# Transformer layer with windowed attention, gated linear attention and gated feed-forward

A Trainium2 kernel in raw Bass for eight cores, and a series of changes to it. Each change is traced through the code, then its result is given.

Each of eight cores processes 2048 tokens of one batch entry in two halves of 1024: norm1, the projections of w_in, windowed attention (att_blocks), gated linear attention (gla_head and chain_pair), w_out with norm2, the FFN, and a final norm. Weights stream through four wsl slots: issue_load() fills slot i % RING and take() hands the slots out in the same order, with nothing comparing the two counters. Python generators in chain_q, side_q and par are advanced by tick(), so the order in which operations are recorded depends on how many ticks have passed. Sched.op keys reads and writes by 256-byte SBUF cells, PSUM banks, weight slots or names and makes an operation depend on earlier recorded writers and readers. Many buffers share bytes above M0, so correctness rests on the recorded order being the intended one.

## The inputs

The reference program's inputs, by name, type and shape, before any split over the cores:

~~~text
x: float32 [8, 2048, 2048]
norm1_w: float32 [1, 2048]
w_in: float32 [1, 2048, 12816]
gla_gate_w2: float32 [1, 16, 1024]
gla_gate_b: float32 [1, 1024]
attn_sinks: float32 [1, 32]
gla_norm_w: float32 [1, 512]
w_out: float32 [1, 2048, 2048]
norm2_w: float32 [1, 2048]
w_ffn_gate: float32 [1, 2048, 5632]
w_ffn_up: float32 [1, 2048, 5632]
w_ffn_down: float32 [1, 5632, 2048]
final_norm_w: float32 [2048]
~~~

## The kernel

This version passes the check below. Parts that the changes do not touch are left out, as marked.

~~~python
import numpy as np
import concourse.bass as bass
import concourse.mybir as mybir
from collections import deque
from concourse.bass_utils import run_bass_kernel_spmd
F32 = mybir.dt.float32
BF16 = mybir.dt.bfloat16
AF = mybir.ActivationFunctionType
ALU = mybir.AluOpType
D = 2048
T = 2048
HT = 1024
NTL = HT // 128
KC = D // 128
FF = 5632
HC = FF // 128
DIN = 12816
O_AQ, O_AK, O_AV, O_GQ, O_GK, O_GV, O_GLR, O_GR, O_GA, O_GB = (
    0, 2048, 2304, 2560, 3584, 4608, 6656, 6672, 8720, 10768)
EPS = 1e-6
NEG = -30000.0
KB = 1024
CELL = 256
RING = 4
PIECES = (15, 15, 14)
ENGS = ("pe", "act", "dve", "pool", "sp")
class Op:
    __slots__ = ("eng", "fn", "deps", "chan", "inc", "signal", "count", "is_dma", "seq")
class Sched:
    def __init__(self, nc):
        self.nc = nc
        self.streams = {e: [] for e in ENGS}
        self.last_w = {}
        self.readers = {}
        self.chan_ops = {}
        self.final_waits = []
    def op(self, eng, fn, reads=(), writes=(), dma=False, chan=None):
        o = Op()
        o.eng = eng
        o.fn = fn
        o.is_dma = dma
        o.inc = 16 if dma else 1
        o.chan = ("dma", chan) if dma else eng
        o.signal = bool(dma)
        o.count = None
        best = {}
        def add(d):
            if (not d.is_dma) and (not dma) and d.eng == eng and eng == "pe":
                return
            b = best.get(d.chan)
            if b is None or d.seq > b.seq:
                best[d.chan] = d
        for r in reads:
            w = self.last_w.get(r)
            if w is not None:
                add(w)
            if isinstance(r, tuple) and r[0] == "ps":
                for rd in self.readers.get(r, {}).values():
                    if rd.eng != eng:
                        add(rd)
        for r in writes:
            w = self.last_w.get(r)
            if w is not None:
                add(w)
            for rd in self.readers.get(r, {}).values():
                add(rd)
        o.deps = list(best.values())
        lst = self.chan_ops.setdefault(o.chan, [])
        o.seq = len(lst)
        lst.append(o)
        wset = set(writes)
        for r in wset:
            self.last_w[r] = o
            self.readers[r] = {}
        for r in reads:
            if r not in wset:
                self.readers.setdefault(r, {})[o.chan] = o
        self.streams[eng].append(o)
        return o
    def finalize_on(self, eng, ops):
        self.final_waits.append((eng, list(ops)))
    def emit(self):
# ... lines 83 to 92 left out
        for chan, ops in self.chan_ops.items():
# ... lines 94 to 100 left out
            if any_sig:
                sems[chan] = nc.alloc_semaphore(name="sm%d" % nsem)
# ... lines 103 to 107 left out
        with nc.Block() as block:
            for e in ENGS:
                stream = self.streams[e]
                fin = finals.get(e, [])
                if not stream and not fin:
                    continue
                def body(engine, stream=stream, fin=fin):
# ... lines 115 to 160 left out
    def f(self, c0, c1):
        b0 = self.off + c0 * self.es
        b1 = self.off + c1 * self.es
        return list(range(b0 // CELL, (b1 + CELL - 1) // CELL))
    @property
    def all(self):
        return self.f(0, self.n)
def build_nc():
    nc = bass.Bass("TRN2", target_bir_lowering=False)
    S = Sched(nc)
    def din(name, shape):
        return nc.dram_tensor(name, list(shape), F32, kind="ExternalInput").ap()
    x = din("x", [T, D])
    w_in = din("w_in", [D, DIN])
    w_out = din("w_out", [D, D])
    w_g = din("w_g", [D, FF])
    w_u = din("w_u", [D, FF])
    w_d = din("w_d", [FF, D])
    n1 = din("n1", [128, KC])
    n2 = din("n2", [128, D])
    sink_l = din("sink_l", [128, 32])
    fnw = din("fnw", [128, D])
    gnw = din("gnw", [128, 512])
    w2r = din("w2r", [96, 1024])
    w2m_d = din("w2m", [128, 4])
    gb_d = din("gb", [128, 8])
    cst = din("cst", [128, 4, 128])
    out = nc.dram_tensor("out", [T, D], F32, kind="ExternalOutput").ap()
    hd = nc.dram_tensor("hd", [T, D], F32, kind="Internal").ap()
    w2d = nc.dram_tensor("w2d", [96, 1024], BF16, kind="Internal").ap()
    sd = nc.dram_tensor("sd", [4, 128, 1024], F32, kind="Internal").ap()
    w_in_v = w_in.rearrange("(k p) c -> p k c", p=128)
    w_out_v = w_out.rearrange("(k p) c -> p k c", p=128)
    w_g_v = w_g.rearrange("(k p) c -> p k c", p=128)
    w_u_v = w_u.rearrange("(k p) c -> p k c", p=128)
    w_d_v = w_d.rearrange("(k p) c -> p k c", p=128)
    TOTAL = 212736
    base = (nc.sbuf_base + 63) // 64 * 64
    cur = [0]
    seen = {}
    def alloc(name, shape, dt, at=None):
        seen[name] = seen.get(name, 0) + 1
        nm = "%s%d" % (name, seen[name])
        if at is None:
            at = cur[0]
            b = Buf(nc, nm, base, at, shape, dt)
            cur[0] = (b.end + CELL - 1) // CELL * CELL
        else:
            b = Buf(nc, nm, base, at, shape, dt)
        assert b.end <= TOTAL, (shape, at, b.end)
        return b
    identb = alloc("identb", [128], BF16)
    nw = alloc("nw", [KC], F32, at=256)
    sink = alloc("sink", [32], F32, at=384)
    pconst = alloc("pconst", [2], F32, at=512)
    gbias = alloc("gbias", [8], F32, at=544)
    w2m = alloc("w2m", [4], F32, at=576)
    cur[0] = 768
    stat = alloc("stat", [64], F32)
    ssb = alloc("ssb", [64], F32)
    kprev = alloc("kprev", [4, 128], BF16)
    vprev = alloc("vprev", [4, 64], BF16)
    tri = alloc("tri", [128], BF16)
    trip = alloc("trip", [128], BF16)
    triq = alloc("triq", [128], BF16)
    wsl = [alloc("wsl", [KC, 512], BF16) for _ in range(RING)]
    X = alloc("X", [KC, HT], BF16)
    mT = alloc("mT", [KC, HT], BF16)
    M0 = cur[0]
    MSZ = TOTAL - M0
    assert MSZ >= 75 * KB + 512, MSZ
    ffT = alloc("ffT", [HC, HT], BF16, at=mT.off)
    yX = alloc("yX", [4, D], F32, at=X.off)
    W0 = M0 + 56 * KB
    assert ffT.end <= W0
    c = M0
    kT = [alloc("kT", [HT], BF16, at=M0 + o_ * KB) for o_ in (44, 46, 36, 38)]
    vT = alloc("vT", [NTL, 256], BF16, at=c + 8 * KB)
    a_sel = alloc("a_sel", [8, 128], F32, at=c + 12 * KB)
    a_P = [alloc("a_P", [8, 128], BF16, at=c + (16 + 2 * j) * KB) for j in range(2)]
    a_q = [alloc("a_q", [4, 512], BF16, at=M0 + 40 * KB), alloc("a_q", [4, 512], BF16, at=c + 20 * KB)]
    a_sg = [alloc("a_sg", [4, 512], BF16, at=c + 32 * KB), alloc("a_sg", [4, 512], BF16, at=c + 24 * KB)]
    a_tmp = [alloc("a_tmp", [512], F32, at=c + (28 + 2 * j) * KB) for j in range(2)]
    a_pc = alloc("a_pc", [8, 128], BF16, at=c)
    a_pp = alloc("a_pp", [8, 128], BF16, at=c + 2 * KB)
    a_sm = [alloc("a_sm", [2, 8], F32, at=c + 4 * KB + 256 * j) for j in range(4)]
    a_sd = [alloc("a_sd", [5, 8], F32, at=c + 5 * KB + 256 * j) for j in range(4)]
    nsink = alloc("nsink", [32], F32, at=c + 6 * KB)
    Sst = [alloc("Sst", [2, 512], F32, at=c + 4 * KB * j) for j in range(2)]
    Sbf = [alloc("Sbf", [2, 512], BF16, at=c + 8 * KB + 2 * KB * j) for j in range(2)]
    g_v = [alloc("g_v", [512], BF16, at=c + (12 + j) * KB) for j in range(4)]
    g_rs = [alloc("g_rs", [512], BF16, at=c + (16 + j) * KB) for j in range(4)]
    g_tmp = [alloc("g_tmp", [512], F32, at=c + (20 + 2 * j) * KB) for j in range(2)]
    g_S2 = [alloc("g_S2", [512], F32, at=c + (24 + 2 * j) * KB) for j in range(2)]
    g_G = [alloc("g_G", [512], BF16, at=c + (28 + j) * KB) for j in range(2)]
    g_ktok = [alloc("g_ktok", [256], BF16, at=c + 30 * KB + 512 * j) for j in range(2)]
    g_attm = [alloc("g_attm", [128], BF16, at=c + 31 * KB + 256 * j) for j in range(2)]
    g_sc = [alloc("g_sc", [3, 2, 8], F32, at=M0 + 75 * KB + 256 * j) for j in range(2)]
    qd = alloc("qd", [2, HT], BF16, at=M0 + 40 * KB)
    ki = alloc("ki", [2, HT], BF16, at=M0 + 44 * KB)
    eg = alloc("eg", [2, 512], F32, at=M0 + 48 * KB)
    ei = alloc("ei", [2, 512], F32, at=M0 + 52 * KB)
    gm_ = alloc("gm_", [2, 512], F32, at=M0 + 56 * KB)
    gl_ = alloc("gl_", [2, 512], F32, at=M0 + 60 * KB)
    w2S = alloc("w2S", [HT], BF16, at=M0 + 64 * KB)
    glrS = alloc("glrS", [HT], BF16, at=M0 + 66 * KB)
    gst = [alloc("gst", [96], BF16, at=M0 + 68 * KB + 256 * j) for j in range(4)]
    gr = [alloc("gr", [2, 64], F32, at=M0 + 69 * KB + 512 * j) for j in range(4)]
    wt = [alloc("wt", [HT], F32, at=M0 + 48 * KB + 4 * KB * j) for j in range(2)]
    wp = [alloc("wp", [HT], BF16, at=M0 + 56 * KB + 2 * KB * j) for j in range(3)]
    gnws = alloc("gnws", [512], F32, at=M0 + 72 * KB)
    scanm = alloc("scanm", [512], BF16, at=M0 + 74 * KB)
    hboff = [48, 52, 32, 36, 40, 44, 24, 28]
    hb = [alloc("hb", [D], BF16, at=M0 + o_ * KB) for o_ in hboff]
    hsl = [alloc("hsl", [512], F32, at=W0 + 3 * KB + 2 * KB * j) for j in range(4)]
    hw = [alloc("hw", [512], F32, at=W0 + 3 * KB + 2 * KB * j) for j in range(8)]
    silu = [alloc("silu", [512], BF16, at=W0 + KB * j) for j in range(3)]
    xnr = [alloc("xnr", [D], BF16, at=W0 + 11 * KB + 4 * KB * j) for j in range(2)]
    n2b = alloc("n2b", [D], F32, at=M0 + 12 * KB)
    fnw_sb = alloc("fnw_sb", [D], F32, at=W0 + 11 * KB)
    xn0 = [alloc("xn0", [D], BF16, at=M0 + o_ * KB) for o_ in (0, 4, 12, 16, 20, 24, 28, 32)]
    ps = [nc.alloc_psum_tensor("ps%d" % i, [128, 512], F32) for i in range(3)]
    psS = nc.alloc_psum_tensor("psS", [128, 4, 512], F32)
    ps += [psS[:, i, :] for i in range(4)]
    ps.append(nc.alloc_psum_tensor("ps7", [128, 512], F32))
    pools = {"m": [0, 1, 2], "s": [3, 4, 5, 6, 7]}
    pix = {"m": 0, "s": 0}
    def bank(p):
        lst = pools[p]
        b = lst[pix[p] % len(lst)]
        pix[p] += 1
        return b
    def trview(b):
        return ps[b][:, 0:256].bitcast(BF16).rearrange("p (a b) -> p a b", a=4)
    stc = [0]
    def scol():
        j = stc[0] % 64
        stc[0] += 1
        return stat.ap[:, j:j + 1], [("st", j)]
    wlist = []
    WQ = {"issued": 0, "used": 0}
    def wkeys(slot, part, nparts):
        return [("w", slot, q) for q in range(4) if q % nparts == part]
    def issue_load():
        i = WQ["issued"]
        if i >= len(wlist):
            return
        slot = i % RING
        parts = wlist[i]
        for p, (dst_fn, src) in enumerate(parts):
            S.op("pool", (lambda e, dst_fn=dst_fn, src=src, slot=slot: e.dma_start(out=dst_fn(wsl[slot].ap), in_=src)),
                 writes=wkeys(slot, p, len(parts)), dma=True, chan=("w", slot, p))
        WQ["issued"] = i + 1
    def take():
        i = WQ["used"]
        WQ["used"] = i + 1
        return i % RING
    def full(w_, src, c0, n=512):
        return [((lambda d, n=n: d[:, :, 0:n]), src[:, :, c0:c0 + n])]
    def wres(slot):
        return [("w", slot, q) for q in range(4)]
    def mm(mms, reads, writes):
        def fn(e):
            ins = None
            for (o_, l_, r_, s0, s1) in mms:
                ins = e.matmul(o_, lhsT=l_, rhs=r_, start=s0, stop=s1)
            return ins
        return S.op("pe", fn, reads=reads, writes=writes)
    def act(out_ap, in_ap, func, reads, writes, **kw):
        S.op("act", lambda e: e.activation(out=out_ap, in_=in_ap, func=func, **kw), reads=reads, writes=writes)
    def tt(eng, out_ap, a, b, op, reads, writes):
        S.op(eng, lambda e: e.tensor_tensor(out=out_ap, in0=a, in1=b, op=op), reads=reads, writes=writes)
    def stt(out_ap, a, sc, b, op0, op1, reads, writes):
        S.op("dve", lambda e: e.scalar_tensor_tensor(out=out_ap, in0=a, scalar=sc, in1=b, op0=op0, op1=op1),
             reads=reads, writes=writes)
    def ts(eng, out_ap, a, s1, s2, op0, op1, reads, writes):
        if s2 is None:
            S.op(eng, lambda e: e.tensor_scalar(out=out_ap, in0=a, scalar1=s1, scalar2=None, op0=op0), reads=reads,
                 writes=writes)
        else:
            S.op(eng, lambda e: e.tensor_scalar(out=out_ap, in0=a, scalar1=s1, scalar2=s2, op0=op0, op1=op1),
                 reads=reads, writes=writes)
    def copy(eng, out_ap, in_ap, reads, writes):
        if eng == "act":
            S.op("act", lambda e: e.copy(out=out_ap, in_=in_ap), reads=reads, writes=writes)
        else:
            S.op(eng, lambda e: e.tensor_copy(out=out_ap, in_=in_ap), reads=reads, writes=writes)
    def memset(eng, ap, v, writes):
        S.op(eng, lambda e: e.memset(ap, v), writes=writes)
    def spdma(out_ap, in_ap, reads, writes, chan):
        return S.op("sp", lambda e: e.dma_start(out=out_ap, in_=in_ap), reads=reads, writes=writes, dma=True, chan=chan)
    def rstd_pool(ss_ap, ss_k, n, f=1.0):
        t_ap, t_k = scol()
        ts("pool", t_ap, ss_ap, f / n, f * EPS, ALU.mult, ALU.add, ss_k, t_k)
        r_ap, r_k = scol()
        tt("pool", r_ap, t_ap, pconst.ap[:, 0:1], ALU.pow, t_k + ["pconst"], r_k)
        return r_ap, r_k
    chain_q = deque()
    side_q = deque()
    def step(q):
        while q:
            try:
                next(q[0])
                return
            except StopIteration:
                q.popleft()
    par = []
    def tick():
        step(chain_q)
        step(side_q)
        for gen in list(par):
            try:
                next(gen)
            except StopIteration:
                par.remove(gen)
    def drain_par():
        while par:
            for gen in list(par):
                try:
                    next(gen)
                except StopIteration:
                    par.remove(gen)
    def spaced(gen):
        for _ in gen:
            yield
            yield
    def sleep(n):
        for _ in range(n):
            yield
    def drain(q):
        while q:
            for _ in q.popleft():
                pass
    cst_tmp = alloc("cst_tmp", [4, 128], F32, at=W0)
    memset("dve", pconst.ap, -0.5, ["pconst"])
    act(ssb.ap[:, 0:1], pconst.ap[:, 0:1], AF.Square, ["pconst"], [("ss", 0, 0)])
# ... lines 397 to 428 left out
    def xk(t):
        return X.k(0, KC, t * 128, (t + 1) * 128)
    XTB = [sum([xk(t) for t in range(tb * 4, tb * 4 + 4)], []) for tb in range(2)]
# ... lines 432 to 435 left out
            def tr(e, q=q, tv=tv):
                ins = None
                for j in range(4):
                    k = q * 4 + j
                    ins = e.transpose(out=tv[:, j, :], in_=src[:, k * 128:(k + 1) * 128], identity=identb.ap)
                return ins
# ... lines 442 to 445 left out
    def xbar(src, src_k, t):
        S.op("sp", lambda e: e.dma_start_transpose(out=X.ap[:, :, t * 128:(t + 1) * 128], in_=src), reads=src_k,
             writes=xk(t), dma=True, chan=("xb", t))
    def norm1_load(half, t, buf):
        r0 = half * HT + t * 128
        S.op("pool", lambda e: e.dma_start(out=buf.ap, in_=x[r0:r0 + 128, :]), writes=buf.all, dma=True,
             chan=("xn", buf.off))
    def norm1_tile(half, t, buf):
        ss, ssk = scol()
        S.op("act", lambda e: e.activation(out=X.ap[:, :, t * 128:(t + 1) * 128],
                                           in_=buf.ap.rearrange("p (a b) -> p a b", a=KC), func=AF.Square,
                                           accum_out=ss), reads=buf.all, writes=xk(t) + ssk)
        r, rk = rstd_pool(ss, ssk, D)
        yield
        ts("dve", buf.ap, buf.ap, r, None, ALU.mult, None, buf.all + rk, buf.all)
        yield
        transposes(buf.ap, buf.all, t)
        yield
    def grp_feat(slot, c0, m, tb, evac):
        b = bank("m")
        mm([(ps[b][0:m, :], wsl[slot].ap[:, k, c0:c0 + m], X.ap[:, k, tb * 512:(tb + 1) * 512], k == 0, k == KC - 1)
            for k in range(KC)], wres(slot) + XTB[tb], [("ps", b)])
        evac(b)
    def grp_tok(slot, c0, n, t, evac):
        b = bank("m")
        mm([(ps[b][:, 0:n], X.ap[:, k, t * 128:(t + 1) * 128], wsl[slot].ap[:, k, c0:c0 + n], k == 0, k == KC - 1)
            for k in range(KC)], wres(slot) + xk(t), [("ps", b)])
        evac(b)
# ... lines 474 to 503 left out
    def v_group(t, vslot):
        def evv(b):
            st_, r_ = gst[t % 4], gr[t % 4]
            z, r1 = r_.ap[:, 0, 0:16], r_.ap[:, 1, 0:16]
            zk, rk = r_.k(0, 1), r_.k(1, 2)
            copy("act", z, ps[b][:, 256:272], [("ps", b)], zk)
            copy("act", vT.ap[:, t, :], ps[b][:, 0:256], [("ps", b)], vT.k(t, t + 1))
            copy("pool", st_.ap[:, 0:48].rearrange("p (a b) -> p a b", a=3), z.unsqueeze(1).to_broadcast([128, 3, 16]),
                 zk, st_.all)
            tt("pool", r1, z, st_.ap[:, 0:16], ALU.subtract, zk + st_.all, rk)
            copy("pool", st_.ap[:, 48:80].rearrange("p (a b) -> p a b", a=2), r1.unsqueeze(1).to_broadcast([128, 2, 16]),
                 rk, st_.all)
            tt("pool", z, r1, st_.ap[:, 48:64], ALU.subtract, rk + st_.all, zk)
            copy("pool", st_.ap[:, 80:96], z, zk, st_.all)
            par.append(glr_tr(t))
        grp_tok(vslot, 0, 272, t, evv)
        tick()
    def k_groups(tb, slot):
        for kp in range(2):
            def evk(b, kp=kp):
                for a in range(2):
                    for dst in range(2):
                        kk = kp * 2 + a
                        copy("act" if dst else "dve",
                             kT[kk].ap[dst * 64:dst * 64 + 64, tb * 512:(tb + 1) * 512],
                             ps[b][a * 64:a * 64 + 64, :], [("ps", b)], kT[kk].f(tb * 512, (tb + 1) * 512))
            grp_feat(slot, kp * 128, 128, tb, evk)
            tick()
    def proj_unit(u, slots, half):
# ... lines 533 to 535 left out
        for pr in range(4):
            def evq(b, pr=pr):
                copy("act", aq.ap[:, pr, :], ps[b][:, :], [("ps", b)], aq.k(pr, pr + 1))
            grp_feat(slots[0], pr * 128, 128, tb, evq)
            if pr == 3 and tb == 1:
                issue_load()
            tick()
        for pr in range(4):
            def evg(b, pr=pr):
                tmp = a_tmp[pr % 2]
                act(tmp.ap, ps[b][:, :], AF.Tanh, [("ps", b)], tmp.all, scale=0.5)
                ts("pool", asg.ap[:, pr, :], tmp.ap, 0.5, 0.5, ALU.mult, ALU.add, tmp.all, asg.k(pr, pr + 1))
            grp_feat(slots[1], pr * 128, 128, tb, evg)
            if pr == 3 and tb == 1:
                issue_load()
            if u == (0, 0) and pr == 0:
                chain_q.append(att_blocks(half))
            tick()
    def vap(kvh, gblk):
        if gblk < 0:
            return vprev.ap[:, kvh, :], vprev.all
        return vT.ap[:, gblk, kvh * 64:(kvh + 1) * 64], vT.k(gblk, gblk + 1)
    SB = [("ps", 3 + i) for i in range(4)]
    sview = psS[:, :, :].rearrange("p b (c k) -> p (b c) k", c=2)
    def att_blocks(half):
        blocks = [(kvh, tb, n) for kvh in range(4) for tb in range(2) for n in range(4)]
        def scores(i):
            kvh, tb, n = blocks[i]
            aq = a_q[tb]
            gb = tb * 4 + n
            first = half == 0 and gb == 0
            qk = aq.k(0, 4, n * 128, (n + 1) * 128)
            l, rd = [], list(qk)
# ... lines 569 to 601 left out
        def exps(i):
            sm, sd_ = a_sm[i % 4], a_sd[i % 4]
            P = a_P[i % 2]
# ... lines 605 to 618 left out
        def trans(i):
            kvh, tb, n = blocks[i]
            P = a_P[i % 2]
            def tr(e):
                ins = None
                for h in range(8):
                    ins = e.transpose(out=tp[:, h, :], in_=P.ap[:, h, :], identity=identb.ap)
                return ins
            S.op("pe", tr, reads=P.all + ["identb"], writes=[("ps", 7)])
            tt("dve", a_pc.ap, tp, tri.ap.unsqueeze(1).to_broadcast([128, 8, 128]), ALU.mult, [("ps", 7), "tri"],
               a_pc.all)
            if half * NTL + tb * 4 + n > 0:
                tt("dve", a_pp.ap, tp, trip.ap.unsqueeze(1).to_broadcast([128, 8, 128]), ALU.mult,
                   [("ps", 7), "trip"], a_pp.all)
        def pv(i):
            kvh, tb, n = blocks[i]
            gb = tb * 4 + n
            kbs = ([(gb - 1, a_pp)] if half * NTL + gb > 0 else []) + [(gb, a_pc)]
            l, rd = [], []
            for j, (blk, pt) in enumerate(kbs):
# ... lines 639 to 649 left out
        N = len(blocks)
# ... lines 651 to 689 left out
    def gates_fin(h, tb):
        sc = g_sc[h % 2]
        act(eg.flat, gm_.flat, AF.Exp, gm_.all, eg.all, scale=1.0 / 16)
        act(ei.flat, gm_.flat, AF.Exp, gm_.all, ei.all, scale=-1.0 / 16)
        for j, (src, col) in enumerate(((gl_, 127), (gm_, 127), (gl_, 63))):
            v = src.flat.rearrange("p (a b c) -> p a b c", a=2, b=4)[:, :, :, col]
            act(sc.ap[:, j, :, tb * 4:(tb + 1) * 4], v, AF.Exp, src.all, [("gsc", h % 2, j, tb)], scale=1.0 / 16)
    def gates_side(h):
        for _ in gates_pre(h, 0):
            yield
        gates_fin(h, 0)
        yield
        for _ in gates_pre(h, 1):
            yield
    def s_init(half, h):
        st_ = Sst[h % 2]
        if half == 0:
            memset("pool", st_.flat, 0.0, st_.all)
        else:
            spdma(st_.flat, sd[h], [("sd", h)], st_.all, ("sl", h % 2))
    def chain_pair(half, h, t0):
        st_, sb_ = Sst[h % 2], Sbf[h % 2]
        sc = g_sc[h % 2]
        def c1(t):
# ... lines 714 to 716 left out
            kk = ki.k(0, 2, t * 128, (t + 1) * 128)
            if half * NTL + t > 0:
                for dk in range(2):
                    act(sb_.ap[:, dk, :], st_.ap[:, dk, :], AF.Copy, st_.k(dk, dk + 1) + [("gsc", h % 2, 2, tb)],
# ... lines 721 to 732 left out
            def tr(e):
                ins = None
                for dk in range(2):
                    ins = e.transpose(out=tv[:, dk, :], in_=ki.ap[:, dk, cs], identity=identb.ap)
                return ins
# ... lines 738 to 740 left out
        def c2(t):
# ... lines 742 to 744 left out
            bo = bank("s")
            first = half * NTL + t == 0
            l = [(ps[bo][:, :], am.ap, v.ap, True, first)]
            rd = am.all + v.all
# ... lines 749 to 753 left out
            G = g_G[t % 2]
# ... lines 755 to 768 left out
        def c3(t):
            G = g_G[t % 2]
            b = bank("s")
            tv = trview(b)
            def tr(e):
                ins = None
                for j in range(4):
                    ins = e.transpose(out=tv[:, j, :], in_=G.ap[:, j * 128:(j + 1) * 128], identity=identb.ap)
                return ins
# ... lines 778 to 792 left out
        c3(b_)
        if t0 == NTL - 2 and half == 0 and h < 3:
            spdma(sd[h], st_.flat, st_.all, [("sd", h)], ("ss", h % 2))
        yield
    def gla_head(half, h):
        slot = take()
        for tb in range(2):
            for dk in range(2):
                def evq(b, dk=dk, tb=tb):
                    stt(qd.ap[:, dk, tb * 512:(tb + 1) * 512], ps[b][:, :], 1.0 / 16, eg.ap[:, dk, :], ALU.mult,
                        ALU.mult, [("ps", b)] + eg.k(dk, dk + 1), qd.k(dk, dk + 1, tb * 512, (tb + 1) * 512))
                grp_feat(slot, dk * 128, 128, tb, evq)
                tick()
            for dk in range(2):
                def evk(b, dk=dk, tb=tb):
                    tt("dve", ki.ap[:, dk, tb * 512:(tb + 1) * 512], ps[b][:, :], ei.ap[:, dk, :], ALU.mult,
                       [("ps", b)] + ei.k(dk, dk + 1), ki.k(dk, dk + 1, tb * 512, (tb + 1) * 512))
                grp_feat(slot, 256 + dk * 128, 128, tb, evk)
                if tb == 1 and dk == 1:
                    issue_load()
                tick()
            if tb == 0:
                gates_fin(h, 1)
        def settle():
            drain(chain_q)
            gbank[0] = "s"
            if h == 0 and half == 0:
                copy("pool", vprev.ap, vT.ap[:, NTL - 1, :].rearrange("p (a b) -> p a b", a=4), vT.k(NTL - 1, NTL),
                     vprev.all)
            if h + 1 < 4:
# ... lines 823 to 827 left out
        for p in range(4):
            if p > 0:
                chain_q.append(chain_pair(half, h, 2 * p - 2))
            for t in (2 * p, 2 * p + 1):
                def evv(b, t=t):
                    copy("act", g_v[t % 4].ap, ps[b][:, :], [("ps", b)], g_v[t % 4].all)
                grp_tok(sv, 0, 512, t, evv)
                if t == NTL - 1:
                    issue_load()
                tick()
                if h == 0 and t == 1:
                    settle()
            for t in (2 * p, 2 * p + 1):
                def evr(b, t=t):
                    tmp = g_tmp[t % 2]
                    rs = g_rs[t % 4]
                    act(tmp.ap, ps[b][:, :], AF.Tanh, [("ps", b)], tmp.all, scale=0.5)
                    stt(rs.ap, tmp.ap, 1.0, ps[b][:, :], ALU.add, ALU.mult, tmp.all + [("ps", b)], rs.all)
                grp_tok(sr, 0, 512, t, evr)
                if t == NTL - 1:
                    issue_load()
                tick()
            for t in (2 * p, 2 * p + 1):
                def evb(b, t=t):
                    tmp = g_tmp[t % 2]
                    rs = g_rs[t % 4]
                    act(tmp.ap, ps[b][:, :], AF.Tanh, [("ps", b)], tmp.all, scale=0.5)
                    stt(rs.ap, tmp.ap, 1.0, rs.ap, ALU.add, ALU.mult, tmp.all + rs.all, rs.all)
                    tt("pool", rs.ap, rs.ap, gnws.ap, ALU.mult, rs.all + gnws.all, rs.all)
                grp_tok(sb2, 0, 512, t, evb)
                if t == NTL - 1:
                    issue_load()
                tick()
            drain(chain_q)
        drain(side_q)
        chain_q.append(chain_pair(half, h, NTL - 2))
    def hview(half, t, g):
        r0 = half * HT + t * 128
        return hd[r0:r0 + 128, g * 512:(g + 1) * 512]
    def norm2_tile(t):
# ... lines 868 to 872 left out
        yield
        stt(hb[t].ap, hb[t].ap, r, n2b.ap, ALU.mult, ALU.mult, hb[t].all + rk + n2b.all, hb[t].all)
        xbar(hb[t].ap, hb[t].all, t)
        yield
    def wout_stage(half):
        seq = [(g, t) for g in range(4) for t in range(NTL)]
        slots = {}
        def xload(i):
            if i >= len(seq):
                return
            g, t = seq[i]
            r0 = half * HT + t * 128
            spdma(hw[i % 8].ap, x[r0:r0 + 128, g * 512:(g + 1) * 512], [], hw[i % 8].all, ("hl", i % 8))
        def hstore(i):
            if i < 0:
                return
            g, t = seq[i]
            spdma(hview(half, t, g), hw[i % 8].ap, hw[i % 8].all, [("h", half, t, g)], ("hs", i % 8))
# ... lines 891 to 893 left out
        for i, (g, t) in enumerate(seq):
            if t == 0:
                slot = take()
            if g == 0 and t == 6:
                drain(chain_q)
                spdma(n2b.ap, n2, [], n2b.all, "n2b")
            b = bank("m")
            mm([(ps[b][:, :], mT.ap[:, k, t * 128:(t + 1) * 128], wsl[slot].ap[:, k, :], k == 0, k == KC - 1)
                for k in range(KC)], wres(slot) + mT.k(0, KC, t * 128, (t + 1) * 128), [("ps", b)])
            if t == NTL - 1:
                issue_load()
            if i >= 2:
                xload(i + 4)
# ... lines 907 to 921 left out
    def ffn_gu(half):
# ... lines 923 to 927 left out
        for j, sub, tb in order:
            if (j, sub, tb) == (0, 0, 1):
                drain_par()
            if (j, sub, tb) == (2, 0, 0) and half == 1:
                load_fnw()
                for t in range(NTL):
                    side_q.append(final_tile(t))
            if (sub, tb) == (0, 0) and j >= 2:
                sls.append(take())
            slot = sls[j]
# ... lines 938 to 952 left out
            if (sub, tb) == (1, 1):
                issue_load()
            tick()
    out_dmas = []
    def final_rstd(half, t):
        s_, sk_ = scol()
        S.op("dve", lambda e: e.tensor_reduce(out=s_, in_=ssb.ap[:, 32 + t * 4:32 + t * 4 + 4],
                                              axis=mybir.AxisListType.X, op=ALU.add),
             reads=[("ssy", t, g) for g in range(4)], writes=sk_)
        return rstd_pool(s_, sk_, D)
    def final_stt(dst, dk_, r, rk, g):
        stt(dst, dst, r, fnw_sb.ap[:, g * 512:(g + 1) * 512], ALU.mult, ALU.mult,
            dk_ + rk + fnw_sb.f(g * 512, (g + 1) * 512), dk_)
    def final_store(half, t, g, src, sk_, chan):
        r0 = half * HT + t * 128
        out_dmas.append(spdma(out[r0:r0 + 128, g * 512:(g + 1) * 512], src, sk_, [("out", half, t, g)], chan))
# ... lines 969 to 982 left out
    def tail_loads(t):
        for g in range(3):
            q = (3 * t + g) % 8
            spdma(tail_ring[q].ap, hview(1, t, g), [("h", 1, t, g)], tail_ring[q].all, ("tl", q))
    def tail_final(t, hslot):
        r, rk = final_rstd(1, t)
        yield
        for g in range(4):
            if t >= 4:
                src, sk_ = yX.ap[:, t - 4, g * 512:(g + 1) * 512], yX.k(t - 4, t - 3, g * 512, (g + 1) * 512)
                ch = ("yo", t, g)
            elif g == 3:
                src, sk_, ch = hsl[hslot].ap, hsl[hslot].all, ("hs", hslot)
            else:
                q = (3 * t + g) % 8
                src, sk_, ch = tail_ring[q].ap, tail_ring[q].all, ("ts", q)
            final_stt(src, sk_, r, rk, g)
            final_store(1, t, g, src, sk_, ch)
        if t in (0, 1):
            yield
            tail_loads(t + 2)
    def load_fnw():
        spdma(fnw_sb.ap, fnw, [], fnw_sb.all, "fnw")
    def down_evac(half, t, g, b, j):
        hs = hsl[j]
        keep = half == 1 and t >= 4
        if keep:
            dst = yX.ap[:, t - 4, g * 512:(g + 1) * 512]
            dk_ = yX.k(t - 4, t - 3, g * 512, (g + 1) * 512)
        else:
            dst, dk_ = hs.ap, hs.all
        tt("dve", dst, ps[b][:, :], hs.ap, ALU.add, [("ps", b)] + hs.all, dk_)
        jk = silu[t % 3]
        ssc = ssb.ap[:, 32 + t * 4 + g:32 + t * 4 + g + 1]
        S.op("act", lambda e: e.activation(out=jk.ap, in_=dst, func=AF.Square, accum_out=ssc), reads=dk_,
             writes=jk.all + [("ssy", t, g)])
        if not keep and not (half == 1 and g == 3):
            spdma(hview(half, t, g), hs.ap, hs.all, [("h", half, t, g)], ("hs", j))
    def norm1_one(t):
        buf = xnr[t % 2]
        norm1_load(1, t, buf)
        for _ in sleep(10):
            yield
        ss, ssk = scol()
        S.op("act", lambda e: e.activation(out=X.ap[:, :, t * 128:(t + 1) * 128],
                                           in_=buf.ap.rearrange("p (a b) -> p a b", a=KC), func=AF.Square,
                                           accum_out=ss), reads=buf.all, writes=xk(t) + ssk)
        r, rk = rstd_pool(ss, ssk, D)
        for _ in sleep(2):
            yield
        ts("dve", buf.ap, buf.ap, r, None, ALU.mult, None, buf.all + rk, buf.all)
        xbar(buf.ap, buf.all, t)
        for _ in sleep(4):
            yield
        xt = X.ap[:, :, t * 128:(t + 1) * 128]
        tt("dve", xt, xt, nw.ap.unsqueeze(2).to_broadcast([128, KC, 128]), ALU.mult, xk(t) + ["nw"], xk(t))
        yield
    def norm1_col(t0):
        for _ in sleep(8 * t0):
            yield
        for t in range(t0, NTL, 2):
            for _ in norm1_one(t):
                yield
    def down_stage(half):
        pools["m"], pools["s"] = [0, 1, 2, 3, 4], [5, 6, 7]
        seq = [(g, t) for g in range(4) for t in range(NTL)]
        def hload(i):
            if i < len(seq):
                g, t = seq[i]
                spdma(hsl[i % 4].ap, hview(half, t, g), [("h", half, t, g)], hsl[i % 4].all, ("hl", i % 4))
        for i in range(3):
            hload(i)
        offs = (0, PIECES[0], PIECES[0] + PIECES[1])
        np3 = len(PIECES)
        def part(p, t, b, slot):
            np_, k0 = PIECES[p], offs[p]
            mm([(ps[b][:, :], ffT.ap[:, k0 + q, t * 128:(t + 1) * 128], wsl[slot].ap[:, q, :],
                 (p == 0 and q == 0), (p == np3 - 1 and q == np_ - 1)) for q in range(np_)],
               wres(slot) + ffT.k(k0, k0 + np_, t * 128, (t + 1) * 128), [("ps", b)])
        for g in range(3):
            sl = [take() for _ in PIECES]
            if g == 0 and half == 0:
                for t in range(2):
                    par.append(norm1_col(t))
            for tg in (0, 4):
                bs = [bank("m") for _ in range(4)]
                for p in range(np3):
                    for t in range(tg, tg + 4):
                        part(p, t, bs[t - tg], sl[p])
                        if tg == 4 and t == NTL - 1:
                            issue_load()
                        if p == np3 - 1:
                            i = g * NTL + t
                            down_evac(half, t, g, bs[t - tg], i % 4)
                            hload(i + 3)
                        tick()
        sl = [take() for _ in PIECES]
        if half == 1:
            fr = [q for q in range(RING) if q not in sl][0]
            tail_ring.extend([alloc("tail", [512], F32, at=wsl[fr].off + 2 * KB * q) for q in range(8)])
            memset("pool", tail_ring[0].ap, 0.0, wres(fr) + sum([q.all for q in tail_ring], []))
            tail_loads(0)
            tail_loads(1)
        for tg, step_ in ((0, 4), (4, 1), (5, 1), (6, 1), (7, 1)):
            bs = [bank("m") for _ in range(step_)]
            for p in range(np3):
                for t in range(tg, tg + step_):
                    part(p, t, bs[t - tg], sl[p])
                    if t == NTL - 1:
                        issue_load()
                    if p == np3 - 1:
                        i = 3 * NTL + t
                        down_evac(half, t, 3, bs[t - tg], i % 4)
                        if half == 1:
                            par.append(tail_final(t, i % 4))
                        if t > 0:
                            hload(i + 2)
                    tick()
        drain(side_q)
        drain_par()
        pools["m"], pools["s"] = [0, 1, 2], [3, 4, 5, 6, 7]
    n1g = [norm1_tile(0, t, xn0[t]) for t in range(NTL)]
    def norm_step(t, n=1):
        if t < NTL:
            for _ in range(n):
                next(n1g[t])
    for t in (0, 1):
        norm1_load(0, t, xn0[t])
    issue_load()
    for t in (2, 3):
        norm1_load(0, t, xn0[t])
    issue_load()
    for t in range(4, 8):
        norm1_load(0, t, xn0[t])
    for half in range(2):
        if half == 1:
            spdma(w2S.ap[0:96, :], w2d, ["w2d"], w2S.all, "w2S")
        S.op("sp", lambda e: e.dma_start(out=gnws.ap, in_=gnw), writes=gnws.all, dma=True, chan="gnw")
        vsl, ksl = take(), take()
        if half == 0:
            norm_step(0)
            norm_step(1)
            issue_load()
            issue_load()
            norm_step(0, 2)
        for tb in range(2):
            for t in range(tb * 4, tb * 4 + 4):
                if half == 0:
                    norm_step(t + 2)
                    norm_step(t + 1, 2)
                v_group(t, vsl)
            k_groups(tb, ksl)
        memset("pool", scanm.ap, 1.0, scanm.all)
        memset("pool", scanm.ap.rearrange("p (a b) -> p a b", a=4)[:, :, 0:1], 0.0, scanm.all)
        ts("dve", nsink.ap, sink.ap, -1.0, None, ALU.mult, None, ["sink"], nsink.all)
        if half == 0:
            side_q.append(w2_split())
        issue_load()
        issue_load()
        if half == 0:
            for kk in range(4):
                copy("pool", kprev.ap[:, kk, :], kT[kk].ap[:, HT - 128:HT], kT[kk].f(HT - 128, HT), kprev.k(kk, kk + 1))
        for kvh in range(4):
            slots = (take(), take())
            for tb in range(2):
                proj_unit((kvh, tb), slots, half)
            if kvh == 1:
                gbank[0] = "m"
                side_q.append(spaced(gates_side(0)))
        drain(side_q)
        for h in range(4):
            gla_head(half, h)
        wout_stage(half)
        ffn_gu(half)
        drain(side_q)
        down_stage(half)
    S.finalize_on("sp", out_dmas)
    S.emit()
    return nc
def _consts():
    j = np.arange(128)[:, None]
    i = np.arange(128)[None, :]
    cst = np.zeros((128, 4, 128), np.float32)
    cst[:, 0, :] = np.eye(128, dtype=np.float32)
    cst[:, 1, :] = np.where(j <= i, 1.0, 0.0)
    cst[:, 2, :] = np.where(j > i, 1.0, 0.0)
    cst[:, 3, :] = np.where(i <= j, 1.0, 0.0)
    return cst
def _w2m():
    m = np.zeros((128, 4), np.float32)
    for blk, piece in enumerate((0, 1, 2, 0, 1, 0)):
        m[blk * 16:(blk + 1) * 16, piece] = 1.0
    return m
def _col_layout(v):
    return np.ascontiguousarray(np.asarray(v, np.float32).reshape(KC, 128).T)
def make_in_maps(inputs, ncores=8):
    f = lambda a: np.ascontiguousarray(np.asarray(a, dtype=np.float32))
    x = f(inputs["x"])
    cst = _consts()
    sinks = f(inputs["attn_sinks"])[0]
    sink_l = np.ascontiguousarray(np.broadcast_to(
        sinks.reshape(4, 4, 2).transpose(0, 2, 1).reshape(1, 32), (128, 32)))
    shared = {
        "w_in": f(inputs["w_in"])[0],
        "w_out": f(inputs["w_out"])[0],
        "w_g": f(inputs["w_ffn_gate"])[0],
        "w_u": f(inputs["w_ffn_up"])[0],
        "w_d": f(inputs["w_ffn_down"])[0],
        "n1": _col_layout(f(inputs["norm1_w"])[0]),
        "n2": np.ascontiguousarray(np.broadcast_to(f(inputs["norm2_w"])[0][None, :], (128, D))),
        "sink_l": sink_l,
        "fnw": np.ascontiguousarray(np.broadcast_to(f(inputs["final_norm_w"])[None, :], (128, D))),
        "gnw": np.ascontiguousarray(np.broadcast_to(f(inputs["gla_norm_w"])[0][None, :], (128, 512))),
        "w2r": np.ascontiguousarray(np.tile(f(inputs["gla_gate_w2"])[0], (6, 1))),
        "w2m": _w2m(),
        "gb": np.ascontiguousarray(f(inputs["gla_gate_b"])[0].reshape(8, 128).T),
        "cst": cst,
    }
    maps = []
    for b in range(ncores):
        m = dict(shared)
        m["x"] = np.ascontiguousarray(x[b])
        maps.append(m)
    return maps
def kernel(**inputs):
    nc = build_nc()
    in_maps = make_in_maps(inputs, 8)
    res = run_bass_kernel_spmd(nc, in_maps, core_ids=list(range(8)))
    return np.stack([np.asarray(r["out"], dtype=np.float32) for r in res.results], axis=0)
~~~

## The check

Each version is built for the chip and then run in the instruction-level simulator with its race detector on. The run must end, and the outputs must be finite and agree with the reference within bounds. A version can fail by a data race (a PSUM bank conflict among them), a semaphore race, a deadlock, NaN or inf, wrong values, a read of memory that it has not written, or a refusal by the build. The simulator fills memory that was never written with NaN and refuses most reads of bytes that still belong to an earlier tile.

## Change 1, to the kernel above

~~~diff
--- before.py
+++ after.py
@@ -276,9 +276,9 @@
     hw = [alloc("hw", [512], F32, at=W0 + 3 * KB + 2 * KB * j) for j in range(8)]
     silu = [alloc("silu", [512], BF16, at=W0 + KB * j) for j in range(3)]
     xnr = [alloc("xnr", [D], BF16, at=W0 + 11 * KB + 4 * KB * j) for j in range(2)]
-    n2b = alloc("n2b", [D], F32, at=M0 + 12 * KB)
+    n2b = alloc("n2b", [D], F32, at=M0)
     fnw_sb = alloc("fnw_sb", [D], F32, at=W0 + 11 * KB)
-    xn0 = [alloc("xn0", [D], BF16, at=M0 + o_ * KB) for o_ in (0, 4, 12, 16, 20, 24, 28, 32)]
+    xn0 = [alloc("xn0", [D], BF16, at=M0 + 4 * KB * j) for j in range(9)]
     ps = [nc.alloc_psum_tensor("ps%d" % i, [128, 512], F32) for i in range(3)]
     psS = nc.alloc_psum_tensor("psS", [128, 4, 512], F32)
     ps += [psS[:, i, :] for i in range(4)]
@@ -1095,17 +1095,14 @@
                         down_evac(half, t, 3, bs[t - tg], i % 4)
                         if half == 1:
                             par.append(tail_final(t, i % 4))
-                        if t > 0:
-                            hload(i + 2)
+                        hload(i + 3)
                     tick()
         drain(side_q)
         drain_par()
         pools["m"], pools["s"] = [0, 1, 2], [3, 4, 5, 6, 7]
-    n1g = [norm1_tile(0, t, xn0[t]) for t in range(NTL)]
-    def norm_step(t, n=1):
-        if t < NTL:
-            for _ in range(n):
-                next(n1g[t])
+    def norm_now(t):
+        for _ in norm1_tile(0, t, xn0[t]):
+            pass
     for t in (0, 1):
         norm1_load(0, t, xn0[t])
     issue_load()
@@ -1114,22 +1111,20 @@
     issue_load()
     for t in range(4, 8):
         norm1_load(0, t, xn0[t])
+    issue_load()
+    issue_load()
     for half in range(2):
         if half == 1:
             spdma(w2S.ap[0:96, :], w2d, ["w2d"], w2S.all, "w2S")
         S.op("sp", lambda e: e.dma_start(out=gnws.ap, in_=gnw), writes=gnws.all, dma=True, chan="gnw")
         vsl, ksl = take(), take()
         if half == 0:
-            norm_step(0)
-            norm_step(1)
-            issue_load()
-            issue_load()
-            norm_step(0, 2)
+            norm_now(0)
+            norm_now(1)
         for tb in range(2):
             for t in range(tb * 4, tb * 4 + 4):
-                if half == 0:
-                    norm_step(t + 2)
-                    norm_step(t + 1, 2)
+                if half == 0 and t >= 2:
+                    norm_now(t)
                 v_group(t, vsl)
             k_groups(tb, ksl)
         memset("pool", scanm.ap, 1.0, scanm.all)
~~~

The change places nine xn0 buffers back to back from M0, moves n2b to M0, runs each first-half norm1_tile whole through norm_now, hoists two issue_load() calls, and makes the last down_stage loop call hload(i + 3) every time. Among the things to be checked are whether each xn0[t] stays clear of vT writes until norm_now(t) reads it, and whether each hsl slot is reloaded only after tail_final reads it.

`vT` stands at `c + 8 * KB` with c = M0 and takes 8 × 256 × 2 bytes, so it fills M0 + 8 KB to M0 + 12 KB. The new list puts `xn0[2]` at M0 + 4 KB × 2 with 2048 × 2 bytes, which is the same 4 KB. Its rows are loaded in the prologue. The loop then runs `v_group(0)` and `v_group(1)` before `norm_now(2)`, and each copies 512 bytes per partition into `vT.ap[:, t, :]`. The Square activation of `norm_now(2)` reads `buf.all`, of which 4 of the 16 cells now have the `vT` copies as `last_w`. It therefore reads 1024 bytes that belong to `vT`. On a chip, tile 2 would be normalised partly from V values.

The `hsl` reload is a second fault. In the second half `hload(28)` at t = 1 refills `hsl[0]` before the `tick()` in which `tail_final(0, 0)` reads it. That code comes at the end of the second half, long after tile 2 of the first half, so the read of `xn0[2]` is met first.

Verdict: it reads memory that it has not written, or goes out of bounds.

Result: the version read memory that it had not written, or went out of bounds.

~~~text
RuntimeError: Attempt to read data for sbuf tensor xn03_165 (id: 128) accessed memory that's potentially conflicting with
  - vT1_68 (line 143, 
~~~

## Change 2, to the kernel above

~~~diff
--- before.py
+++ after.py
@@ -1101,11 +1101,9 @@
         drain(side_q)
         drain_par()
         pools["m"], pools["s"] = [0, 1, 2], [3, 4, 5, 6, 7]
-    n1g = [norm1_tile(0, t, xn0[t]) for t in range(NTL)]
-    def norm_step(t, n=1):
-        if t < NTL:
-            for _ in range(n):
-                next(n1g[t])
+    def norm_now(t):
+        for _ in norm1_tile(0, t, xn0[t]):
+            pass
     for t in (0, 1):
         norm1_load(0, t, xn0[t])
     issue_load()
@@ -1114,22 +1112,20 @@
     issue_load()
     for t in range(4, 8):
         norm1_load(0, t, xn0[t])
+    issue_load()
+    issue_load()
     for half in range(2):
         if half == 1:
             spdma(w2S.ap[0:96, :], w2d, ["w2d"], w2S.all, "w2S")
         S.op("sp", lambda e: e.dma_start(out=gnws.ap, in_=gnw), writes=gnws.all, dma=True, chan="gnw")
         vsl, ksl = take(), take()
         if half == 0:
-            norm_step(0)
-            norm_step(1)
-            issue_load()
-            issue_load()
-            norm_step(0, 2)
+            norm_now(0)
+            norm_now(1)
         for tb in range(2):
             for t in range(tb * 4, tb * 4 + 4):
-                if half == 0:
-                    norm_step(t + 2)
-                    norm_step(t + 1, 2)
+                if half == 0 and t >= 2:
+                    norm_now(t)
                 v_group(t, vsl)
             k_groups(tb, ksl)
         memset("pool", scanm.ap, 1.0, scanm.all)
~~~

The change replaces the staggered norm_step calls with norm_now, which runs each first-half norm1_tile to its end before v_group(t), and moves two issue_load() calls from after the first take() pair to before the half loop. Two things are to be checked: whether the four early loads each fill a wsl slot with no pending reader, and whether xn0[t] stays intact until norm_now(t) reads it.

The two earlier calls and the two hoisted ones give i = 0 to 3, so the loads go to slots 0, 1, 2 and 3 before any `take()` hands a slot to a matmul; no reader of a slot exists. The first pair of takes returns 0 and 1. The next calls stand after the `nsink` operation, when eight `v_group` and two `k_groups` are recorded. Entries 4 and 5 then target slots 0 and 1, and Sched.op adds those recorded readers as dependencies. Slots 2 and 3 keep entries 2 and 3 for kvh = 0.

The `xn0` buffers take 4 KB each at 0, 4, 12, 16, 20, 24, 28 and 32 KB above M0, ending at 36 KB. `v_group` writes `vT` at 8 to 12 KB and `gst` and `gr` from 68 KB; `k_groups(0)` writes `kT` at 36 to 40 and 44 to 48 KB. None of these meets a loaded tile. The activation reads `buf.all`, whose last writer is that tile's `norm1_load`. `norm_now(t)` finishes tile t of X before `v_group(t)`, and tiles 0 to 3 before `k_groups(0)`.

Verdict: it passes the check.

Result: the version passed the check.

## Change 3, to the kernel above

~~~diff
--- before.py
+++ after.py
@@ -1095,8 +1095,7 @@
                         down_evac(half, t, 3, bs[t - tg], i % 4)
                         if half == 1:
                             par.append(tail_final(t, i % 4))
-                        if t > 0:
-                            hload(i + 2)
+                        hload(i + 3)
                     tick()
         drain(side_q)
         drain_par()
~~~

The change makes the final column group of down_stage call hload(i + 3) after every down_evac, where it called hload(i + 2) for t > 0 only. Two things are to be checked: whether each hsl slot is reloaded only after tail_final has been recorded reading and storing it, and whether every tile of that group is loaded into hsl exactly once before its down_evac.

`tail_final(t, hslot)` computes `final_rstd`, yields, and for t < 4 reads and stores `hsl[hslot]` only in its second step; each `tick()` gives one step. In the second half, t = 0 has i = 24: `tail_final(0, 0)` is appended and the tick runs its first step. At t = 1, i = 25, `hload(i + 3)` records a load of `hview(1, 4, 3)` into `hsl[28 % 4]`, slot 0, and only the tick after it runs `final_stt` and `final_store` on that slot. Sched makes them wait for the load, so columns 1536 to 2047 of tile 0 are stored from tile 4's residual. `hload(29)` and `hload(30)` do the same to tiles 1 and 2. `final_stt` works in place, so `down_evac` of tiles 4 to 6 then adds a scaled residual.

The load count is right: the third group ends with `hload(26)`, and t = 0 to 4 load 27 to 31 once each, before their `down_evac`. In the first half `down_evac` records its own store before the reload. Every access is ordered, so tiles 0 to 2 and 4 to 6 of the second half are simply computed from wrong data.

Verdict: it gives wrong values.

Result: the version gave wrong values.

~~~text
output 0 (8, 2048, 2048): relative error 2.886e-01 (under 2e-2 is asked for); farthest at (4, 1135, 1779): -3.8834478855133057 for 3.2393877506256104
~~~
